# A change to a kernel

A Trainium2 kernel in Tile. Each change is traced through the code before it is run; then its result is given, and at the end why.

## The inputs

From the reference program:

~~~python
D_MODEL = 1024
BATCH = 1
SEQ = 1024
DEPTH = 1
DEC_BATCH = 1
DEC_SEQ = 64
PAST_LEN = 1024
CHUNK = 64
MLP_CHUNK = 128
D_MIX = D_MODEL
D_GMLP = D_MIX // 2
D_POOL = D_MIX - D_GMLP
GMLP_HEADS = 8
GMLP_HEAD_DIM = D_GMLP // GMLP_HEADS
POOL_WINDOWS = (2, 4, 8, 16)
POOL_GROUPS = len(POOL_WINDOWS)
POOL_GROUP_DIM = D_POOL // POOL_GROUPS
POOL_HIST = max(POOL_WINDOWS) - 1
D_IN_PROJ = 2 * D_GMLP + D_POOL
D_FF = ((8 * D_MODEL + 3 * 256 - 1) // (3 * 256)) * 256
EPS = 1e-6
kernel_name = "hybrid_gmlp_pool_streaming_encoder_step"
_drawn_inputs = setup_inputs
def setup_inputs(seed: int = 0) -> dict:
    key = jax.random.key(seed)
    ks = jax.random.split(key, 17)
    f32 = jnp.float32
    def nrm(k, shape, scale):
        return jax.random.normal(k, shape, f32) * scale
    def gain(k, shape):
        return 1.0 + 0.05 * jax.random.normal(k, shape, f32)
    return {
        'x_prompt': nrm(ks[0], (BATCH, SEQ, D_MODEL), 1.0),
        'x_sample': nrm(ks[1], (DEC_BATCH, DEC_SEQ, D_MODEL), 1.0),
        'state_pool': nrm(ks[2], (DEPTH, DEC_BATCH, POOL_HIST, D_POOL), 1.0),
        'g_mix': gain(ks[3], (DEPTH, D_MODEL)),
        'w_in': nrm(ks[4], (DEPTH, D_MODEL, D_IN_PROJ), D_MODEL ** -0.5),
        'g_v': gain(ks[5], (DEPTH, D_GMLP)),
        'w_spatial': nrm(ks[6], (DEPTH, GMLP_HEADS, MLP_CHUNK, MLP_CHUNK), MLP_CHUNK ** -0.5),
        'b_spatial': gain(ks[7], (DEPTH, GMLP_HEADS, MLP_CHUNK)),
        'w_pool': nrm(ks[8], (DEPTH, POOL_GROUPS, POOL_GROUP_DIM, POOL_GROUP_DIM), POOL_GROUP_DIM ** -0.5),
        'pool_scale': gain(ks[9], (DEPTH, D_POOL)),
        'g_branch': gain(ks[10], (DEPTH, D_MIX)),
        'w_out': nrm(ks[11], (DEPTH, D_MIX, D_MODEL), D_MIX ** -0.5),
        'g_ffn': gain(ks[12], (DEPTH, D_MODEL)),
        'w_gate': nrm(ks[13], (DEPTH, D_MODEL, D_FF), D_MODEL ** -0.5),
        'w_up': nrm(ks[14], (DEPTH, D_MODEL, D_FF), D_MODEL ** -0.5),
        'w_down': nrm(ks[15], (DEPTH, D_FF, D_MODEL), D_FF ** -0.5),
        'g_final': gain(ks[16], (D_MODEL,)),
    }
def setup_inputs(seed=0):
    import zlib
    import numpy as np
    out = dict(_drawn_inputs(seed))
    spreads = {}
    factors = {'b_spatial': 2.825}
    for name, (base, spread) in spreads.items():
        noise = np.random.default_rng([zlib.crc32(name.encode()), seed]).standard_normal(out[name].shape)
        drawn = base * np.exp(spread * noise) if base else spread * noise
        out[name] = __import__('jax').numpy.asarray(drawn.astype(out[name].dtype))
    for name, factor in factors.items():
        out[name] = (out[name] * factor).astype(out[name].dtype)
    return out
~~~

## The kernel

This version passes the check below.

~~~python
from contextlib import ExitStack
from functools import partial
import concourse.bass as bass
import concourse.tile as tile
from concourse import mybir
from concourse.masks import make_identity
from concourse._compat import with_exitstack
F32 = mybir.dt.float32
F32R = mybir.dt.float32r
AF = mybir.ActivationFunctionType
ALU = mybir.AluOpType
P = 128
D = 1024
KT = 8
S1 = 64
S0 = 1024
T = S1 + S0
NB = 9
HALF = 512
NF = 22
GROUPS = (4, 4, 3)
HIST = 15
EPS = 1e-6
AHEAD = 2
WARM = 9
EARLY = 3
Q = 272
CH = ((0, 364), (364, 726), (726, 1088))
XW = HIST + S1 + HIST + S0
XP = HIST + S1 + HIST
def tok0(b):
    return 0 if b == 0 else S1 + P * (b - 1)
def rows(b):
    return S1 if b == 0 else P
@with_exitstack
def encoder_kernel(ctx: ExitStack, tc: tile.TileContext, xT, w_in, w_out, w_gu, w_down,
                   w_spT, w_pool, hist, vec, g_rows, yT, hist_p, hist_s, v_s):
    nc = tc.nc
    const = ctx.enter_context(tc.tile_pool(name="const", bufs=1))
    big = ctx.enter_context(tc.tile_pool(name="big", bufs=1))
    raws = ctx.enter_context(tc.tile_pool(name="raws", bufs=3))
    ring = ctx.enter_context(tc.tile_pool(name="ring", bufs=3))
    tmps = ctx.enter_context(tc.tile_pool(name="tmps", bufs=5))
    dram = ctx.enter_context(tc.tile_pool(name="dram", bufs=1, space=bass.MemoryType.DRAM))
    psum = tc.alloc_tile_pool(name="psum", bufs=8, space=bass.MemoryType.PSUM)
    def bank():
        return psum.tile([P, 512], F32, tag="ps", name="ps")
    def tmp():
        return tmps.tile([P, 2 * Q], F32, tag="t", name="t")[:, 0:512]
    def tmp2():
        return tmps.tile([P, 2 * Q], F32, tag="t", name="t")
    def raw_tile(shape):
        return raws.tile(shape, F32, tag="raw", name="raw")
    def ring_pair(shape):
        hi = ring.tile(shape, F32R, tag="rh", name="rh", padded_shape=None)
        lo = ring.tile(shape, F32R, tag="rl", name="rl", padded_shape=None)
        return hi, lo
    def f(ap):
        return ap.bitcast(F32)
    def passes(ps, pairs, first=True, last=True):
        n = 3 * len(pairs)
        i = 0
        for (wh, wl), (xh, xl) in pairs:
            for a, b in ((wh, xh), (wh, xl), (wl, xh)):
                nc.tensor.matmul(ps, a, b, start=first and i == 0, stop=last and i == n - 1)
                i += 1
    idle = big.tile([P, 512], F32R, tag="Ah", name="idle")
    nc.vector.memset(idle.bitcast(F32), 0.0)
    ps = bank()
    for _ in range(WARM):
        nc.tensor.matmul(ps, idle[:, 0:P], idle, start=True, stop=True)
    vec_sb = const.tile([P, 44], F32, name="vec_sb")
    nc.sync.dma_start(vec_sb, vec)
    g_mix, g_ffn, g_fin, g_br = (vec_sb[:, 8 * i:8 * i + 8] for i in range(4))
    p_scale = vec_sb[:, 32:36]
    b_sp = vec_sb[:, 36:44]
    ident = const.tile([P, P], F32, name="ident")
    ones = const.tile([P, 1], F32, name="ones")
    nc.vector.memset(ones, 1.0)
    nc.scalar.copy(ident[:, 0:1], ones)
    make_identity(nc, ident)
    mhalf = const.tile([P, NB], F32, name="mhalf")
    nc.vector.memset(mhalf, -0.5)
    rcnt = const.tile([P, HIST], F32, name="rcnt")
    for t in range(HIST):
        nc.gpsimd.memset(rcnt[:, t:t + 1], 1.0 / (t + 1))
    gv_b = big.tile([P, HALF], F32, tag="E", name="gv_b")
    ps_g = const.tile([P, 4], F32, name="ps_g")
    nc.vector.tensor_tensor(out=ps_g, in0=p_scale, in1=g_br[:, 4:8], op=ALU.mult)
    def rstd(sumsq, dim, name):
        ps = bank()
        for b in range(NB):
            nc.tensor.matmul(ps[:, b:b + 1], sumsq[:, tok0(b):tok0(b) + P], ones, start=True, stop=True)
        m = const.tile([P, NB], F32, name=f"m_{name}")
        nc.vector.tensor_scalar(out=m, in0=ps[:, 0:NB], scalar1=1.0 / dim, scalar2=EPS, op0=ALU.mult, op1=ALU.add)
        r = const.tile([P, NB], F32, name=f"r_{name}")
        nc.gpsimd.tensor_tensor(out=r, in0=m, in1=mhalf, op=ALU.pow)
        return r
    def over_tokens(r, out):
        for b0, b1 in ((0, 4), (4, 8), (8, 9)):
            ps = bank()
            at = tok0(b0)
            for b in range(b0, b1):
                n, o = rows(b), tok0(b) - at
                nc.tensor.transpose(ps[:, o:o + n], r[0:n, b:b + 1].to_broadcast([n, P]), ident[0:n, 0:n])
            n = tok0(b1 - 1) + rows(b1 - 1) - at
            nc.vector.tensor_copy(out[:, at:at + n], ps[:, 0:n])
    def pow_col(ss, dim, name):
        m = const.tile([P, 1], F32, name=f"m_{name}")
        nc.gpsimd.tensor_scalar(out=m, in0=ss, scalar1=1.0 / dim, scalar2=EPS, op0=ALU.mult, op1=ALU.add)
        r = const.tile([P, 1], F32, name=f"r_{name}")
        nc.gpsimd.tensor_tensor(out=r, in0=m, in1=mhalf[:, 0:1], op=ALU.pow)
        return r
    def load(src, shape):
        raw = raw_tile(shape)
        nc.sync.dma_start(raw, src)
        return raw
    def split(raw, hi, lo, gain=None, ks=None):
        if gain is not None and raw.shape[2] >= HALF:
            for k in ks or range(raw.shape[1]):
                nc.scalar.activation(hi[:, k], raw[:, k], AF.Copy, scale=gain[:, k:k + 1])
                nc.vector.scalar_tensor_tensor(out=lo[:, k], in0=raw[:, k], scalar=gain[:, k:k + 1],
                                               in1=f(hi[:, k]), op0=ALU.mult, op1=ALU.subtract)
            return
        if gain is not None:
            nc.vector.tensor_tensor(out=raw, in0=raw, in1=gain.unsqueeze(2).to_broadcast(list(raw.shape)), op=ALU.mult)
        nc.scalar.copy(hi, raw)
        nc.vector.tensor_tensor(out=lo, in0=raw, in1=f(hi), op=ALU.subtract)
    def block(src, shape, gain=None, tags=None):
        raw = load(src, shape)
        if tags is None:
            hi, lo = ring_pair(shape)
        elif callable(tags):
            hi, lo = tags()
        else:
            hi, lo = (big.tile(shape, F32R, tag=t, name="w" + t) for t in tags)
        split(raw, hi, lo, gain)
        return hi, lo
    stream, ready = [], []
    def prefetch(n):
        while stream and len(ready) < n:
            ready.append(block(*stream.pop(0)))
    def weights(ahead=AHEAD):
        prefetch(1 + ahead)
        return ready.pop(0)
    Hh = [big.tile([P, T], F32R, tag=f"Hh{k}", name=f"Hh{k}") for k in range(KT)]
    Hl = [big.tile([P, T], F32R, tag=f"Hl{k}", name=f"Hl{k}") for k in range(6)]
    Hl67 = big.tile([P, 2, T], F32R, tag="Hl67", name="Hl67")
    Hl += [Hl67[:, 0], Hl67[:, 1]]
    sqacc = big.tile([P, T], F32, tag="sq", name="sqx")
    def square_add(acc, x, c, first, scale=1.0):
        a, e = c
        if first:
            nc.scalar.activation(acc[:, a:e], x, AF.Square, scale=scale)
        else:
            t = tmp()
            nc.scalar.activation(t[:, 0:e - a], x, AF.Square, scale=scale)
            nc.gpsimd.tensor_tensor(out=acc[:, a:e], in0=acc[:, a:e], in1=t[:, 0:e - a], op=ALU.add)
    SH = [P, 2, HALF]
    SB8 = [P, KT, P]
    w_in_b = w_in[2].rearrange("a p b c -> (a p b c)").rearrange("(g p k c) -> g p k c", g=4, p=P, k=KT)
    order = (3, 2, 1, 0)
    utags = (None, None, None, ("R", "sq"))
    stream += [(w_in[0, kp], SH, g_mix[:, 2 * kp:2 * kp + 2], (f"B{kp}h", f"B{kp}l")) for kp in range(1, 4)]
    stream += [(w_in_b[g], SB8, g_mix) for g in order]
    stream += [(w_in[1, kp], SH, g_mix[:, 2 * kp:2 * kp + 2], utags[kp]) for kp in range(4)]
    stream += [(w_out[m], SB8, None) for _ in range(2) for m in range(KT)]
    first_tiles = (1, 2, 3, 4, 5, 6)
    vps = {b: bank() for b in first_tiles}
    def tok_pairs(w, ks, b):
        a = tok0(b)
        return [((Hh[k][:, a:a + P], Hl[k][:, a:a + P]), (w[k // 2][0][:, k % 2], w[k // 2][1][:, k % 2])) for k in ks]
    xr = [big.tile([P, 4, T], F32, tag=t, name="xr" + t) for t in ("C", "Al")]
    mid = tok0(5)
    wr = raw_tile(SH)
    vw = [tuple(big.tile(SH, F32R, tag=t, name="w" + t) for t in ("B0h", "B0l"))]
    for k in range(KT):
        raw = xr[k // 4][:, k % 4]
        parts = ((0, mid), (mid, T)) if k < 2 else ((0, T),)
        if k < 2:
            nc.sync.dma_start(wr[:, k], w_in[0, 0][:, k])
        for a, e in parts:
            nc.sync.dma_start(raw[:, a:e], xT[k][:, a:e])
        if k < 2:
            split(wr, *vw[0], g_mix[:, 0:2], (k,))
        for a, e in parts:
            nc.scalar.copy(Hh[k][:, a:e], raw[:, a:e])
            nc.vector.tensor_tensor(out=Hl[k][:, a:e], in0=raw[:, a:e], in1=f(Hh[k][:, a:e]), op=ALU.subtract)
        for c in CH:
            square_add(sqacc, raw[:, c[0]:c[1]], c, k == 0)
        if k % 2 and k < 6:
            vw.append(weights(0))
        for b in first_tiles:
            passes(vps[b], tok_pairs(vw, (k,), b), k == 0, k == KT - 1)
    nc.sync.dma_start(gv_b, g_rows[0].partition_broadcast(P))
    ps = bank()
    passes(ps, tok_pairs(vw, range(KT), 7))
    vps[7] = ps
    r1 = rstd(sqacc, D, "x")
    prefetch(2)
    Vh = big.tile([P, NB, HALF], F32R, tag="Ah", name="Vh")
    Vl = big.tile([P, NB, HALF], F32R, tag="Al", name="Vl")
    def v_evac(b, ps):
        g = tmp()
        nc.scalar.activation(g, ps, AF.Gelu, scale=r1[:, b:b + 1])
        ss = const.tile([P, 1], F32, name=f"ssv{b}")
        nc.scalar.activation(ps, g, AF.Square, accum_out=ss)
        r = pow_col(ss, HALF, f"v{b}")
        v = tmp()
        nc.vector.scalar_tensor_tensor(out=v, in0=g, scalar=r, in1=gv_b, op0=ALU.mult, op1=ALU.mult)
        if b == 0:
            nc.sync.dma_start(v_s, v[0:S1])
        nc.scalar.copy(Vh[:, b], v)
        nc.vector.tensor_tensor(out=Vl[:, b], in0=v, in1=f(Vh[:, b]), op=ALU.subtract)
    for b in first_tiles + (7,):
        v_evac(b, vps[b])
    for b in (8, 0):
        ps = bank()
        passes(ps, tok_pairs(vw, range(KT), b))
        v_evac(b, ps)
    R1 = big.tile([P, T], F32, tag="R", name="R1")
    over_tokens(r1, R1)
    sp_raw = load(w_spT, [P, 8, P])
    nc.vector.memset(sp_raw[S1:P, :, 0:S1], 0.0)
    Sh = big.tile([P, 8, P], F32R, tag="B0h", name="Sh")
    Sl = big.tile([P, 8, P], F32R, tag="B0l", name="Sl")
    split(sp_raw, Sh, Sl)
    SPB = big.tile([P, NB, HALF], F32, tag="C", name="SPB")
    def spatial():
        for h in range(8):
            for q in range(2):
                o = 64 * h + 32 * q
                ps = bank()
                out = ps[:, 0:NB * 32].rearrange("p (b c) -> p b c", c=32)
                passes(out, [((Sh[:, h], Sl[:, h]), (Vh[:, :, o:o + 32], Vl[:, :, o:o + 32]))])
                if q:
                    nc.vector.tensor_scalar(out=SPB[:, :, o:o + 32], in0=out, scalar1=b_sp[:, h:h + 1], scalar2=None,
                                            op0=ALU.add)
                else:
                    nc.scalar.activation(SPB[:, :, o:o + 32], out, AF.Identity, bias=b_sp[:, h:h + 1])
    YB = {}
    def h_pair(k, c):
        return Hh[k][:, c[0]:c[1]], Hl[k][:, c[0]:c[1]]
    def kt_pairs(w, c):
        return [((w[0][:, k], w[1][:, k]), h_pair(k, c)) for k in range(KT)]
    def pool_in(between=None):
        w = weights()
        out = []
        for c in CH:
            out.append(bank())
            passes(out[-1][:, 0:c[1] - c[0]], kt_pairs(w, c))
            if between and c == CH[0]:
                between()
        return out
    def pool_x(i, g, banks):
        x = X[:, i % 2]
        nc.vector.memset(x[:, HIST + S1:XP], 0.0)
        nc.sync.dma_start(x[:, 0:HIST], hist[g])
        for c, ps in zip(CH, banks):
            for a, e, o in ((0, S1, HIST), (S1, T, HIST + HIST)):
                a, e = max(a, c[0]), min(e, c[1])
                if a < e:
                    nc.vector.tensor_tensor(out=x[:, o + a:o + e], in0=ps[:, a - c[0]:e - c[0]], in1=R1[:, a:e], op=ALU.mult)
        nc.sync.dma_start(hist_p[g], x[:, XW - HIST:XW])
        nc.sync.dma_start(hist_s[g], x[:, S1:S1 + HIST])
    def pool_d(i, g):
        x = X[:, i % 2]
        s = x
        for j in range(g + 1):
            o = X[:, 2 + j % 2]
            w = 1 << j
            lo = 2 * w - 1
            nc.vector.tensor_tensor(out=o[:, lo:XW], in0=s[:, lo:XW], in1=s[:, lo - w:XW - w], op=ALU.add)
            s = o
        w = 2 << g
        o = X[:, 2 + (g + 1) % 2]
        nc.vector.scalar_tensor_tensor(out=o[:, HIST:XW], in0=s[:, HIST:XW], scalar=1.0 / w, in1=x[:, HIST:XW],
                                       op0=ALU.mult, op1=ALU.subtract)
        n = w - 1
        nc.vector.tensor_tensor(out=o[:, XP:XP + n], in0=s[:, XP:XP + n], in1=rcnt[:, 0:n], op=ALU.mult)
        nc.vector.tensor_tensor(out=o[:, XP:XP + n], in0=o[:, XP:XP + n], in1=x[:, XP:XP + n], op=ALU.subtract)
        dh = big.tile([P, T], F32R, tag=f"B{g}h", name="dh")
        dl = big.tile([P, T], F32R, tag=f"B{g}l", name="dl")
        for a, e, at in ((0, S1, HIST), (S1, T, XP)):
            src = o[:, at:at + e - a]
            nc.scalar.copy(dh[:, a:e], src)
            nc.vector.tensor_tensor(out=dl[:, a:e], in0=src, in1=f(dh[:, a:e]), op=ALU.subtract)
        return dh, dl
    def pool_mm(i):
        g, d = order[i], ds[i]
        y = Y32[i]
        for c in CH:
            ps = bank()[:, 0:c[1] - c[0]]
            passes(ps, [((Ph[:, g], Pl[:, g]), (d[0][:, c[0]:c[1]], d[1][:, c[0]:c[1]]))])
            nc.scalar.copy(y[:, c[0]:c[1]], ps)
            square_add(sqb, ps, c, i == 0, p_scale[:, g:g + 1])
    def pool_norm(g, d, y):
        yh, yl = d
        nc.vector.scalar_tensor_tensor(out=y, in0=y, scalar=ps_g[:, g:g + 1], in1=RB, op0=ALU.mult, op1=ALU.mult)
        nc.scalar.copy(yh, y)
        nc.vector.tensor_tensor(out=yl, in0=y, in1=f(yh), op=ALU.subtract)
        YB[g] = (yh, yl)
    banks = pool_in()
    wp_raw = load(w_pool, [P, 4, P])
    PP = big.tile([P, 2, 4, P], F32R, tag="E", name="PP")
    Ph, Pl = PP[:, 0], PP[:, 1]
    split(wp_raw, Ph, Pl)
    spatial()
    X = big.tile([P, 4, XW], F32, tag="Ah", name="X")
    Y3 = big.tile([P, 4, T], F32, tag="Al", name="Y3")
    Y32 = [Y3[:, 0], Y3[:, 1], Y3[:, 2], X[:, 0, 0:T]]
    sqb = Y3[:, 3]
    ds = {}
    for i, g in enumerate(order):
        if i:
            banks = pool_in(partial(pool_mm, i - 2) if i > 1 else None)
        pool_x(i, g, banks)
        ds[i] = pool_d(i, g)
    uw = [weights(0) for _ in range(4)]
    ya = {}
    def u_tile(b):
        ps = bank()
        passes(ps, tok_pairs(uw, range(KT), b))
        u = tmp()
        nc.scalar.activation(u, ps, AF.Gelu, scale=r1[:, b:b + 1])
        return u, ps
    def ya_tile(b, u, ps):
        nc.vector.tensor_tensor(out=u, in0=u, in1=SPB[:, b], op=ALU.mult)
        ss = const.tile([P, 1], F32, name=f"ssa{b}")
        nc.scalar.activation(ps, u, AF.Square, accum_out=ss)
        ya[b] = u, pow_col(ss, HALF, f"a{b}")
    def ya_norm(b):
        u, r = ya[b]
        nc.vector.scalar_tensor_tensor(out=u, in0=u, scalar=r, in1=gb_b, op0=ALU.mult, op1=ALU.mult)
        ya[b] = u
    Yh = Yl = None
    def ya_transpose(b):
        n, a = rows(b), tok0(b)
        ps = bank()
        for k in range(4):
            nc.tensor.transpose(ps[:, k * P:k * P + n], ya[b][0:n, k * P:(k + 1) * P], ident[0:n, 0:n])
        v = ps.rearrange("p (k t) -> p k t", k=4)[:, :, 0:n]
        nc.scalar.copy(Yh[:, :, a:a + n], v)
        nc.vector.tensor_tensor(out=Yl[:, :, a:a + n], in0=v, in1=f(Yh[:, :, a:a + n]), op=ALU.subtract)
    def u_next(b):
        ya_tile(b, *u_tile(b))
    u_next(0)
    pool_mm(2)
    u_next(1)
    u_next(2)
    pool_mm(3)
    gb_b = big.tile([P, HALF], F32, tag="E", name="gb_b")
    nc.sync.dma_start(gb_b, g_rows[1].partition_broadcast(P))
    u_next(3)
    rb = rstd(sqb, HALF, "b")
    u_next(4)
    RB = X[:, 1, 0:T]
    over_tokens(rb, RB)
    for i, g in enumerate(order):
        pool_norm(g, ds[i], Y32[i])
    Yh = big.tile([P, 4, T], F32R, tag="Ah", name="Yh")
    Yl = big.tile([P, 4, T], F32R, tag="Al", name="Yl")
    for b in range(5, NB):
        ya_norm(b - 5)
        ya_transpose(b - 5)
        u_next(b)
    for b in range(NB - 5, NB):
        ya_norm(b)
    ya_transpose(NB - 5)
    ya_transpose(NB - 4)
    psum.release()
    psum2 = ctx.enter_context(tc.tile_pool(name="psum2", bufs=4, space=bass.MemoryType.PSUM, reuse_waits="tile"))
    def bank2():
        return psum2.tile([P, 2, 512], F32, tag="ps", name="ps")
    def bank():
        return bank2()[:, 0]
    def tokens(ap, x):
        return ap[:, 2 * Q * x:2 * Q * (x + 1)]
    def quarter(c):
        return c * Q, (c + 1) * Q
    def pair(ap):
        return ap.rearrange("p (n t) -> p n t", n=2)
    def sub(o, a, b):
        nc.vector.tensor_tensor(out=o, in0=a, in1=b, op=ALU.subtract)
    def add(o, a, b):
        nc.vector.tensor_tensor(out=o, in0=a, in1=b, op=ALU.add)
    BLOCKS = [(i, o, min(P, 2 * Q - o)) for i, o in enumerate(range(0, 2 * Q, P))]
    def stat(sums, dim, name):
        ps = bank()
        for i, o, n in BLOCKS:
            for k, (a, at) in enumerate(sums):
                nc.tensor.matmul(ps[0:n, i:i + 1], a[:, at + o:at + o + n], ones, start=k == 0, stop=k == len(sums) - 1)
        q = len(BLOCKS)
        m = const.tile([P, q], F32, name=f"m_{name}")
        r = const.tile([P, q], F32, name=f"r_{name}")
        for i, j, n in ((0, q - 1, P), (q - 1, q, BLOCKS[-1][2])):
            nc.vector.tensor_scalar(out=m[0:n, i:j], in0=ps[0:n, i:j], scalar1=1.0 / dim, scalar2=EPS,
                                    op0=ALU.mult, op1=ALU.add)
            nc.gpsimd.tensor_tensor(out=r[0:n, i:j], in0=m[0:n, i:j], in1=mhalf[0:n, i:j], op=ALU.pow)
        return r
    def row(r, out):
        R = bank2().rearrange("p a t -> p (a t)")
        for i, o, n in BLOCKS:
            nc.tensor.transpose(R[:, o:o + n], r[0:n, i:i + 1].to_broadcast([n, P]), ident[0:n, 0:n])
        nc.vector.tensor_copy(out, R[:, 0:2 * Q])
    x1d = dram.tile([KT, P, T], F32, name="x1d")
    wod = dram.tile([KT, 2, P, KT * P], F32, name="wod")
    X0 = big.tile([P, KT, 2, Q], F32, tag="C", name="X0")
    X1a = big.tile([P, 4, 2, Q], F32, tag="E", name="X1a")
    X1b = big.tile([P, 4, 2, Q], F32, tag="Hl67", name="X1b")
    XA, XB = (X0[:, 0:4], X1a), (X0[:, 4:8], X1b)
    sq2 = big.tile([P, T], F32, tag="sq", name="sq2")
    sums = [[(sq2, 2 * Q * x)] for x in range(2)]
    def w_half(w, x):
        ps = bank2()
        for n in range(2):
            a, e = quarter(2 * x + n)
            passes(ps[:, n, 0:Q], [((w[0][:, 4 + g], w[1][:, 4 + g]), (YB[g][0][:, a:e], YB[g][1][:, a:e])) for g in order]
                   + [((w[0][:, k], w[1][:, k]), (Yh[:, k, a:e], Yl[:, k, a:e])) for k in range(4)])
        return ps[:, :, 0:Q]
    def load_x(m, x):
        t = tmp2()
        nc.sync.dma_start(t, tokens(xT[m], x))
        return t
    def out_evac(m, x, xr, ps):
        o = (XA if m < 4 else XB)[x][:, m % 4]
        add(o, ps, pair(xr))
        o = o.rearrange("p n t -> p (n t)")
        nc.sync.dma_start(tokens(x1d[m], x), o)
        if m < KT - 2:
            square_sum(sq2, o, x, m == 0)
        else:
            sums[x].append((square(o), 0))
    def square(v):
        t = tmp2()
        nc.scalar.activation(t, v, AF.Square)
        return t
    def square_sum(acc, v, x, first):
        a = tokens(acc, x)
        if first:
            nc.scalar.activation(a, v, AF.Square)
        else:
            t = tmp2()
            nc.scalar.activation(t, v, AF.Square)
            nc.gpsimd.tensor_tensor(out=a, in0=a, in1=t, op=ALU.add)
    R0 = [(big.tile([P, 4, Q], F32R, tag=f"Hh{c}", name=f"R0h{c}"),
           big.tile([P, 4, Q], F32R, tag=f"Hl{c}" if c < 6 else "Hh7", name=f"R0l{c}")) for c in range(7)]
    R1 = []
    def make_R1():
        h = big.tile([P, 4, 4, Q], F32R, tag="Ah", name="R1h")
        l = big.tile([P, 4, 4, Q], F32R, tag="Al", name="R1l")
        R1.extend((h[:, c], l[:, c]) for c in range(4))
        R1.extend((big.tile([P, 4, Q], F32R, tag=f"B{c}h", name=f"R1h{c + 4}"),
                   big.tile([P, 4, Q], F32R, tag=f"B{c}l", name=f"R1l{c + 4}")) for c in range(3))
    RR = (R0, R1)
    B11, T3, B21, B22, T1, T2, T4 = range(7)
    SEQ = (B11, T1, T2, B21, T3, B22, T4)
    def prep(x):
        r = stat(sums[x], D, f"f{x}")
        yield
        R = tmp2()
        row(r, R)
        A, B = XA[x], XB[x]
        b11, b12, b21, b22 = A[:, :, 0], A[:, :, 1], B[:, :, 0], B[:, :, 1]
        def norm(m):
            v = (A if m < 4 else B)[:, m % 4]
            nc.vector.scalar_tensor_tensor(out=v, in0=v, scalar=g_ffn[:, m:m + 1], in1=pair(R),
                                           op0=ALU.mult, op1=ALU.mult)
        def put(c, v):
            h, l = RR[x][c]
            nc.scalar.copy(h, v)
            sub(l, v, f(h))
        for m in range(4):
            norm(m)
        put(B11, b11)
        yield
        sub(b11, b12, b11)
        put(T1, b11)
        yield
        for m in range(4, 8):
            norm(m)
        sub(b12, b12, b22)
        sub(b11, b22, b11)
        put(T2, b11)
        yield
        put(B21, b21)
        sub(b11, b21, b11)
        yield
        put(T3, b12)
        yield
        put(B22, b22)
        yield
        put(T4, b11)
    f_free, w_free = [], []
    stream_w, loaded, made, left = [], [], [], [0]
    def load_w():
        while stream_w and len(f_free) >= 3:
            src, n = stream_w.pop(0)
            slots = [f_free.pop(0) for _ in range(3)]
            F = [slot[:, :, 0:n] for slot in slots]
            nc.sync.dma_start(F[0][:, 0], src[0])
            nc.sync.dma_start(F[2], src[2:4].rearrange("q p c -> p q c"))
            nc.sync.dma_start(F[1][:, 1], src[1])
            loaded.append((F, n, slots))
    def steps():
        while True:
            load_w()
            (F0, F1, F3), n, slots = loaded.pop(0)
            def put(F, k=2):
                slot = w_free.pop(0)
                h, l = (t[:, 0:k, 0:n] for t in slot)
                nc.scalar.copy(h, F[:, 0:k])
                sub(l, F[:, 0:k], f(h))
                made.append((h, l, slot))
            add(F0[:, 1], F3[:, 1], F3[:, 0])
            put(F0)
            yield
            sub(F1[:, 0], F0[:, 1], F0[:, 0])
            put(F1)
            yield
            sub(F0[:, 0], F3[:, 1], F0[:, 0])
            sub(F0[:, 1], F1[:, 1], F1[:, 0])
            put(F0)
            yield
            put(F3, 1)
            give(f_free, slots)
            load_w()
            yield
    retired = []
    def give(free, slots):
        free.extend(slots)
        for fr in (f_free, w_free):
            fr[:] = [slot for slot in fr if id(slot) not in retired]
    step = steps()
    def fill():
        while w_free and left[0]:
            left[0] -= 1
            next(step)
    def products(n, xs, after, between=None, keep=None, kept=None):
        x0, x1 = xs[0], xs[-1] + 1
        banks = {}
        for c, b, half, what in ((B11, "a", 0, "p1"), (T1, "c", 1, "p5"), (T2, "a", 0, "u2"), (B21, "b", 1, "p2"),
                                 (T3, "a", 0, "u3"), (B22, "c", 1, "p53"), (T4, "a", 0, "c21")):
            fill()
            wh, wl, slot = (made if kept is None else kept)[0]
            start = b not in banks
            if start:
                banks[b] = bank2()
            ps = banks[b]
            K = n // P
            for x in xs:
                xh, xl = RR[x][c]
                i = 0
                for k in range(K):
                    for w, v in ((wh, xh), (wh, xl), (wl, xh)):
                        nc.tensor.matmul(ps[:, x, 0:Q], w[:, half, k * P:(k + 1) * P], v[:, k],
                                         start=start and i == 0, stop=i == 3 * K - 1, skip_group_check=True)
                        i += 1
            if half or what == "c21":
                if keep is None:
                    give(w_free, [(made if kept is None else kept).pop(0)[2]])
                else:
                    keep.append(made.pop(0))
            after(what, ps[:, x0:x1, 0:Q])
            if between:
                between(c)
    def grab(ps, xs):
        t = tmp2()[:, 0:Q * len(xs)].rearrange("p (x t) -> p x t", t=Q)
        nc.scalar.copy(t, ps)
        return t
    gd = dram.tile([NF // 2, 7, P, 2, Q], F32, name="gd")
    G = [None, None]
    def gu_unit(j, xs, between=None, **how):
        if j % 2 == 0 and how.get("kept") is None:
            G[:] = [big.tile([P, 2, 2, Q], F32, tag=t, name="G") for t in ("B3h", "B3l")]
        g = G[j % 2]
        g1, g2 = (g[:, n, xs[0]:xs[-1] + 1] for n in range(2))
        s = {}
        def after(what, ps):
            if what in ("p1", "p5", "u2", "u3"):
                s[what] = grab(ps, xs)
            if what == "p2":
                add(s["p1"], ps, s["p1"])
                nc.scalar.activation(s["p1"], s["p1"], AF.Silu)
            if what == "u3":
                add(s["u3"], s["u3"], s["p5"])
            if what == "p53":
                add(s["u2"], ps, s["u2"])
                nc.scalar.activation(s["u2"], s["u2"], AF.Silu)
            if what == "c21":
                nc.vector.tensor_tensor(out=g1, in0=ps, in1=s["p1"], op=ALU.mult)
                nc.vector.tensor_tensor(out=g2, in0=s["u3"], in1=s["u2"], op=ALU.mult)
        products(HALF, xs, after, between, **how)
    def g_operands(p, xs):
        a, e = xs[0], xs[-1] + 1
        G1, G2 = (g[:, :, a:e] for g in G)
        G3 = big.tile([P, 2, 2, Q], F32, tag="sq", name="G3")[:, :, a:e]
        t4 = tmp2().rearrange("p (x t) -> p x t", x=2)[:, a:e]
        def store(c, v, n=2):
            nc.sync.dma_start(gd[p, c:c + n, :, a:e].rearrange("c p x t -> p c x t"), v)
        sub(G3[:, 0], G1[:, 1], G1[:, 0])
        sub(G1[:, 1], G1[:, 1], G2[:, 1])
        store(B11, G1)
        sub(G3[:, 1], G2[:, 1], G3[:, 0])
        store(B21, G2)
        sub(t4, G2[:, 0], G3[:, 1])
        store(T1, G3)
        store(T4, t4.unsqueeze(1), 1)
    SPLIT, LATER = 2, 6
    units = [(j, (0,)) for j in range(SPLIT)] + [(j, (0, 1)) for j in range(SPLIT, NF)]
    units[LATER:LATER] = [(j, (1,)) for j in range(SPLIT)]
    MP = range(KT // 2)
    downs, base, off = [], 0, 0
    for gi, J in enumerate(GROUPS):
        size = 4 * P * J * P
        src = [w_down[off + q * size:off + (q + 1) * size].rearrange("(q p c) -> q p c", q=4, p=P) for q in range(4)]
        downs.append((base, J, src))
        base, off = base + J, off + 4 * size
    stream_w += [(w_gu[j], HALF) for j, _ in units]
    for _, J, src in downs:
        stream_w += [(src[q], J * P) for q in MP]
    left[0] = 4 * len(stream_w)
    kept = []
    def keep(w):
        for hl, t in enumerate(w):
            nc.sync.dma_start(wod[len(kept), hl], f(t).rearrange("p k c -> p (k c)"))
        kept.append(w)
    def reload(m):
        w = ring_pair(SB8)
        for hl, t in enumerate(w):
            nc.sync.dma_start(f(t).rearrange("p k c -> p (k c)"), wod[m, hl])
        return w
    again = []
    xrs = [load_x(0, 0)]
    for m in range(KT):
        w = weights(min(AHEAD, KT - 1 - m))
        keep(w)
        xrs.append(load_x((m + 1) % KT, (m + 1) // KT))
        ps = w_half(w, 0)
        if m < 3:
            ya_transpose(NB - 3 + m)
        out_evac(m, 0, xrs.pop(0), ps)
        if m >= KT - 2:
            again.append(reload(m - KT + 2))
    pieces = prep(0)
    for m in range(KT):
        w = again.pop(0)
        if m + 1 < KT:
            xrs.append(load_x(m + 1, 1))
        ps = w_half(w, 1)
        out_evac(m, 1, xrs.pop(0), ps)
        next(pieces, None)
        if m + 2 < KT:
            again.append(reload(m + 2))
        if m == 1:
            f_free += [raws.tile([P, 2, HALF], F32, tag="raw", name="F") for _ in range(3)]
            load_w()
        if m >= KT - 3:
            w_free.append((ring.tile([P, 2, HALF], F32R, tag="rh", name="Wh"),
                           ring.tile([P, 2, HALF], F32R, tag="rl", name="Wl")))
            fill()
    for _ in pieces:
        pass
    make_R1()
    f_free.append(big.tile([P, 2, HALF], F32, tag="R", name="F"))
    pieces = prep(1)
    def g_load(c, base, J, x):
        h, l = (t[:, 0:J] for t in RR[x][c])
        nc.sync.dma_start(f(l), gd[base:base + J, c, :, x].rearrange("j p t -> p j t"))
    def g_split(c, J, x):
        h, l = (t[:, 0:J] for t in RR[x][c])
        nc.scalar.copy(h, f(l))
        sub(l, f(l), f(h))
    def g_next(base, J, x):
        def between(c):
            g_load(c, base, J, x)
            g_split(c, J, x)
        return between
    for i, (j, xs) in enumerate(units):
        if i == SPLIT:
            e = big.tile([P, 2, 2, HALF], F32, tag="E", name="F")
            c = big.tile([P, 4, 2, HALF], F32, tag="C", name="F")
            wx = big.tile([P, 2, 2, HALF], F32R, tag="Hl67", name="W")
            extra = [e[:, 0], e[:, 1]] + [c[:, n] for n in range(4)]
            f_free += extra
            extra_w = (wx[:, 0], wx[:, 1])
            w_free.append(extra_w)
        if i == len(units) - 5:
            retired[:] = [id(slot) for slot in extra]
            give(f_free, [])
        if i < len(units) - 1:
            gu_unit(j, xs, lambda c: next(pieces, None))
        else:
            kept = []
            gu_unit(j, (0,), g_next(0, GROUPS[0], 0), keep=kept)
            gu_unit(j, (1,), g_next(0, GROUPS[0], 1), kept=kept)
        if j % 2:
            g_operands(j // 2, xs)
    acc = [None] * KT
    def acc_load(m):
        nc.sync.dma_start(acc[m], x1d[m])
    def acc_tiles():
        c = big.tile([P, 4, T], F32, tag="C", name="accC")
        e = big.tile([P, 2, T], F32, tag="E", name="accE")
        acc[0:6] = [c[:, 0], c[:, 1], c[:, 2], c[:, 3], e[:, 0], e[:, 1]]
        for m in range(6):
            acc_load(m)
    def acc_last():
        retired[:] = [id(extra_w)]
        give(w_free, [(big.tile([P, 2, HALF], F32R, tag="B3h", name="Wh"),
                       big.tile([P, 2, HALF], F32R, tag="B3l", name="Wl"))])
    def acc_rest():
        l = big.tile([P, 2, T], F32, tag="Hl67", name="accL")
        acc[6:8] = [l[:, 0], l[:, 1]]
        for m in (6, 7):
            acc_load(m)
    def down_unit(q, J, xs, between=None, **how):
        s = {}
        def at(m, n):
            return acc[2 * q + m].rearrange("p (x n t) -> p x n t", x=2, n=2)[:, xs[0]:xs[-1] + 1, n]
        def more(m, n, v):
            add(at(m, n), v, at(m, n))
        def after(what, ps):
            if what in ("p1", "p5", "u2", "u3"):
                s[what] = grab(ps, xs)
            if what == "p2":
                more(0, 0, ps)
                more(0, 0, s["p1"])
            if what == "u3":
                more(1, 1, s["u3"])
                more(1, 1, s["p5"])
            if what == "p53":
                more(0, 1, ps)
                more(0, 1, s["u2"])
            if what == "c21":
                more(1, 0, ps)
        products(J * P, xs, after, between, **how)
    def finish(x, last):
        r = stat([(sq3, 2 * Q * x)] + [(t, 0) for t in last], D, f"o{x}")
        yield
        R = tmp2()
        row(r, R)
        for m in range(KT):
            v = tokens(acc[m], x)
            nc.vector.scalar_tensor_tensor(out=v, in0=v, scalar=g_fin[:, m:m + 1], in1=R, op0=ALU.mult, op1=ALU.mult)
            (nc.sync if m % 2 else nc.scalar).dma_start(tokens(yT[m], x), v)
            yield
    acc_tiles()
    sq3 = None
    for gi, (base, J, _) in enumerate(downs):
        final = gi == len(downs) - 1
        if final:
            sq3 = big.tile([P, T], F32, tag="sq", name="sq3")
        for q in MP:
            if 0 < q < MP[-1]:
                down_unit(q, J, (0, 1))
            elif q < MP[-1] or not final:
                kept = []
                for x, how in enumerate((dict(keep=kept), dict(kept=kept))):
                    nxt = g_next(*downs[gi + 1][0:2], x) if q else None
                    down_unit(q, J, (x,), nxt, **how)
                if gi == 0 and q == 0:
                    acc_last()
            if gi == 0 and q == 1:
                acc_rest()
            if final and q < MP[-1]:
                for m in (2 * q, 2 * q + 1):
                    for x in range(2):
                        square_sum(sq3, tokens(acc[m], x), x, m == 0)
    kept, q = [], MP[-1]
    down_unit(q, J, (0,), keep=kept)
    done = finish(0, [square(tokens(acc[m], 0)) for m in (2 * q, 2 * q + 1)])
    down_unit(q, J, (1,), lambda c: next(done, None), kept=kept)
    for _ in done:
        pass
    for _ in finish(1, [square(tokens(acc[m], 1)) for m in (2 * q, 2 * q + 1)]):
        pass
def kernel(**inputs):
    import numpy as np
    import concourse.bacc as bacc
    from concourse.bass_utils import run_bass_kernel_spmd
    a = {k: np.asarray(v) for k, v in inputs.items()}
    x = np.concatenate([a["x_sample"].reshape(S1, D), a["x_prompt"].reshape(S0, D)], axis=0)
    w_in = a["w_in"][0].reshape(KT, P, 3, HALF)
    uvx = {1: w_in[:, :, 0], 0: w_in[:, :, 1], 2: w_in[:, :, 2]}
    parts = [np.ascontiguousarray(uvx[i].reshape(4, 2, P, HALF).transpose(0, 2, 1, 3)) for i in (0, 1)]
    parts.append(np.ascontiguousarray(uvx[2].reshape(KT, P, 4, P).transpose(2, 1, 0, 3)).reshape(parts[0].shape))
    def blocks(w):
        n = w.shape[1] // P
        return np.ascontiguousarray(w.reshape(KT, P, n, P).transpose(2, 1, 0, 3))
    def cols(v):
        return v.reshape(-1, P).T
    def quads(w):
        q = w.reshape(2, 2, 4, P, NF, P).transpose(4, 0, 1, 3, 2, 5)
        return np.ascontiguousarray(np.stack([q[:, 0, 0], q[:, 0, 1], q[:, 1, 1], q[:, 1, 0]], axis=1)).reshape(NF, 4, P, HALF)
    wd = a["w_down"][0].reshape(NF // 2, 2, P, KT // 2, 2, P)
    downs, base = [], 0
    for J in GROUPS:
        q = wd[base:base + J].transpose(3, 4, 1, 2, 0, 5)
        q = np.stack([q[:, 0, 0], q[:, 0, 1], q[:, 1, 1], q[:, 1, 0]], axis=1)
        downs.append(np.ascontiguousarray(q).reshape(-1))
        base += J
    arrays = {
        "xT": np.ascontiguousarray(x.T).reshape(KT, P, T),
        "w_in": np.stack(parts),
        "w_out": blocks(a["w_out"][0]),
        "w_gu": quads(np.stack([a["w_gate"][0], a["w_up"][0]])),
        "w_down": np.concatenate(downs),
        "w_spT": np.ascontiguousarray(a["w_spatial"][0].transpose(2, 0, 1)),
        "w_pool": np.ascontiguousarray(a["w_pool"][0].transpose(1, 0, 2)),
        "hist": np.ascontiguousarray(a["state_pool"].reshape(HIST, HALF).T).reshape(4, P, HIST),
        "vec": np.ascontiguousarray(np.concatenate(
            [cols(a["g_mix"]), cols(a["g_ffn"]), cols(a["g_final"]), cols(a["g_branch"]), cols(a["pool_scale"]),
             a["b_spatial"][0].T], axis=1)),
        "g_rows": np.stack([a["g_v"].reshape(HALF), a["g_branch"].reshape(D)[:HALF]]),
    }
    outs = {"yT": (KT, P, T), "hist_p": (4, P, HIST), "hist_s": (4, P, HIST), "v_s": (S1, HALF)}
    nc = bacc.Bacc("TRN2", target_bir_lowering=False, num_devices=1, dynamic_dma_scratch_size=1024)
    args = [nc.dram_tensor(f"in_{k}", list(v.shape), mybir.dt.from_np(v.dtype), kind="ExternalInput").ap() for k, v in arrays.items()]
    args += [nc.dram_tensor(f"out_{k}", list(s), F32, kind="ExternalOutput").ap() for k, s in outs.items()]
    with tile.TileContext(nc) as tc:
        encoder_kernel(tc, *args)
    got = run_bass_kernel_spmd(nc, [{f"in_{k}": v for k, v in arrays.items()}], core_ids=[0]).results[0]
    y = np.ascontiguousarray(got["out_yT"].reshape(D, T).T)
    def hist_out(n):
        return np.ascontiguousarray(got[n].reshape(HALF, HIST).T).reshape(1, 1, HIST, HALF)
    return (np.ascontiguousarray(y[S1:]).reshape(1, S0, D), np.ascontiguousarray(y[:S1]).reshape(1, S1, D),
            hist_out("out_hist_p"), hist_out("out_hist_s"), got["out_v_s"].reshape(1, 1, S1, HALF))
~~~

## The check

Each version is built for the chip and then run in the instruction-level simulator with its race detector on. The run must end, and the outputs must be finite and agree with the reference within bounds. A version can fail by a data race, a semaphore race, a deadlock, NaN or inf, wrong values, a read of memory that it has not written, or a refusal by the build. The simulator fills memory that was never written with NaN and refuses most reads of bytes that still belong to an earlier tile. Tile gives a tile its slot at its first write; tiles of one tag take their slots in the order in which the code first writes them, while other ready work may be reordered; a deadlock over slots is found when the kernel is built.

## Change 1, to the kernel above

~~~diff
--- before.py
+++ after.py
@@ -23,7 +23,7 @@
 EPS = 1e-6
 AHEAD = 2
 WARM = 9
-EARLY = 3
+FILL = range(1, 8)
 Q = 272
 CH = ((0, 364), (364, 726), (726, 1088))
 XW = HIST + S1 + HIST + S0
@@ -447,8 +447,7 @@
            big.tile([P, 4, Q], F32R, tag=f"Hl{c}" if c < 6 else "Hh7", name=f"R0l{c}")) for c in range(7)]
     R1 = []
     def make_R1():
-        h = big.tile([P, 4, 4, Q], F32R, tag="Ah", name="R1h")
-        l = big.tile([P, 4, 4, Q], F32R, tag="Al", name="R1l")
+        h, l = (t.rearrange("p c (k t) -> p c k t", k=4) for t in (Yh, Yl))
         R1.extend((h[:, c], l[:, c]) for c in range(4))
         R1.extend((big.tile([P, 4, Q], F32R, tag=f"B{c}h", name=f"R1h{c + 4}"),
                    big.tile([P, 4, Q], F32R, tag=f"B{c}l", name=f"R1l{c + 4}")) for c in range(3))
@@ -571,7 +570,7 @@
     gd = dram.tile([NF // 2, 7, P, 2, Q], F32, name="gd")
     G = [None, None]
     def gu_unit(j, xs, between=None, **how):
-        if j % 2 == 0 and how.get("kept") is None:
+        if j % 2 == 0 and "kept" not in how:
             G[:] = [big.tile([P, 2, 2, Q], F32, tag=t, name="G") for t in ("B3h", "B3l")]
         g = G[j % 2]
         g1, g2 = (g[:, n, xs[0]:xs[-1] + 1] for n in range(2))
@@ -606,9 +605,9 @@
         sub(t4, G2[:, 0], G3[:, 1])
         store(T1, G3)
         store(T4, t4.unsqueeze(1), 1)
-    SPLIT, LATER = 2, 6
-    units = [(j, (0,)) for j in range(SPLIT)] + [(j, (0, 1)) for j in range(SPLIT, NF)]
-    units[LATER:LATER] = [(j, (1,)) for j in range(SPLIT)]
+    LATER = 6
+    units = [(0, (0,), 0), (1, (0,), 1), (1, (1,), 2)] + [(j, (0, 1), 0) for j in range(2, NF)]
+    units.insert(LATER, (0, (1,), 0))
     MP = range(KT // 2)
     downs, base, off = [], 0, 0
     for gi, J in enumerate(GROUPS):
@@ -616,7 +615,7 @@
         src = [w_down[off + q * size:off + (q + 1) * size].rearrange("(q p c) -> q p c", q=4, p=P) for q in range(4)]
         downs.append((base, J, src))
         base, off = base + J, off + 4 * size
-    stream_w += [(w_gu[j], HALF) for j, _ in units]
+    stream_w += [(w_gu[j], HALF) for j, _, how in units if how < 2]
     for _, J, src in downs:
         stream_w += [(src[q], J * P) for q in MP]
     left[0] = 4 * len(stream_w)
@@ -652,17 +651,25 @@
         next(pieces, None)
         if m + 2 < KT:
             again.append(reload(m + 2))
-        if m == 1:
+        if m == 0:
             f_free += [raws.tile([P, 2, HALF], F32, tag="raw", name="F") for _ in range(3)]
-            load_w()
+            f_free.append(big.tile([P, 2, HALF], F32, tag="R", name="F"))
+            once = [(Yh[:, k:k + 2, 0:HALF], Yl[:, k:k + 2, 0:HALF]) for k in (0, 2)]
+            retired[:] = [id(slot) for slot in once]
+            w_free += once
+        if m in FILL:
+            fill()
         if m >= KT - 3:
             w_free.append((ring.tile([P, 2, HALF], F32R, tag="rh", name="Wh"),
                            ring.tile([P, 2, HALF], F32R, tag="rl", name="Wl")))
             fill()
     for _ in pieces:
         pass
+    wc = big.tile([P, 2, 2, 2, HALF], F32R, tag="C", name="W")
+    c_pairs = [(wc[:, i, 0], wc[:, i, 1]) for i in range(2)]
+    w_free += c_pairs
+    fill()
     make_R1()
-    f_free.append(big.tile([P, 2, HALF], F32, tag="R", name="F"))
     pieces = prep(1)
     def g_load(c, base, J, x):
         h, l = (t[:, 0:J] for t in RR[x][c])
@@ -676,25 +683,35 @@
             g_load(c, base, J, x)
             g_split(c, J, x)
         return between
-    for i, (j, xs) in enumerate(units):
-        if i == SPLIT:
+    gx = dram.tile([P, 2, Q], F32, name="gx")
+    kept = []
+    for i, (j, xs, how) in enumerate(units):
+        if i == 3:
+            for _ in pieces:
+                pass
             e = big.tile([P, 2, 2, HALF], F32, tag="E", name="F")
-            c = big.tile([P, 4, 2, HALF], F32, tag="C", name="F")
             wx = big.tile([P, 2, 2, HALF], F32R, tag="Hl67", name="W")
-            extra = [e[:, 0], e[:, 1]] + [c[:, n] for n in range(4)]
+            extra = [e[:, 0], e[:, 1]]
             f_free += extra
             extra_w = (wx[:, 0], wx[:, 1])
             w_free.append(extra_w)
         if i == len(units) - 5:
-            retired[:] = [id(slot) for slot in extra]
+            retired[:] = [id(slot) for slot in extra + c_pairs]
             give(f_free, [])
-        if i < len(units) - 1:
-            gu_unit(j, xs, lambda c: next(pieces, None))
+        if i == LATER:
+            gu_unit(j, xs)
+            nc.sync.dma_start(G[1][:, :, 1], gx)
+            g_operands(0, xs)
+        elif i == 2:
+            gu_unit(j, xs, lambda c: next(pieces, None), kept=kept)
+            nc.sync.dma_start(gx, G[1][:, :, 1])
+        elif i < len(units) - 1:
+            gu_unit(j, xs, lambda c: next(pieces, None), **(dict(keep=kept) if how else {}))
         else:
             kept = []
             gu_unit(j, (0,), g_next(0, GROUPS[0], 0), keep=kept)
             gu_unit(j, (1,), g_next(0, GROUPS[0], 1), kept=kept)
-        if j % 2:
+        if j % 2 and how < 2:
             g_operands(j // 2, xs)
     acc = [None] * KT
     def acc_load(m):
~~~

### Trace

1. The hunks in order.
 - `EARLY` goes and `FILL = range(1, 8)` comes in.
 - `make_R1` views the live `Yh`, `Yl` (tags Ah, Al) instead of new tiles.
 - `gu_unit` allocates `G` when j is even and `"kept" not in how`.
 - `units` become triples, with (1,(1,),2) as third entry and (0,(1,),0) inserted at `LATER = 6`.
 - `stream_w` skips entries with how 2.
 - The F slots (raw, R) arrive at m == 0. Two retired weight pairs `once` in `Yh`/`Yl` enter `w_free`, and `fill()` runs for m in FILL.
 - After `prep(0)`, `wc` on tag C gives two weight pairs.
 - The unit loop starts its extras at i == 3, uses DRAM `gx`, and treats i == LATER and i == 2 specially.

2. `once` against the second `w_half` pass. Do the weights overwrite live tokens? `once` covers `Yh[:, k:k + 2, 0:HALF]`, tokens 0 to 511. `w_half(w, 1)` reads quarters 2 and 3, tokens 544 to 1087. Of the two `w_half` passes, only `w_half(w, 0)`, in the loop that ends before, reads tokens 0 to 543. The `ya_transpose` writes end at m = 2 of that first loop. The accesses are on one tile, so Tile orders write after read. Shapes match: [P,2,512] in F32R, as for the ring slots.

3. Slot walk.
 - m = 0: `f_free` = raw0, raw1, raw2, R; `w_free` = once0, once1.
 - m = 1: `fill()` loads unit 0 into the three raws. Two steps consume once0 and once1, and `w_free` is empty.
 - m = 2 to 4: nothing.
 - m = 5: one ring pair, step 3.
 - m = 6: one ring pair, step 4. `give(f_free, slots)` makes four free F slots, and `load_w` takes R, raw0, raw1 for unit 1.
 - m = 7: a ring pair makes unit 1's first operand.
 - Then the two `c_pairs` make its second and third.
 
 `retired` holds once, and the filter in `give` meets an empty `w_free` at m = 6, so nothing is lost early. `loaded.pop(0)` always finds an entry.

4. Tag R at m == 0: do older readers remain? Its former holders are the first `R1`, last read in `pool_x`, and the u weight of `utags[3]`, last read in `u_tile(8)`. Both are traced before the output projection. Tag C: `X0` serves x = 0 only, and `for _ in pieces: pass` has exhausted `prep(0)` before `wc` is written. `wc` is 2·2·2·512·4 = 16384 bytes, below `X0`'s 17408.

5. Does `prep(1)` overwrite once while unit 0 still reads it? `R1[0..3]` are `Yh[:, 0..3]`. Unit 0 uses once0 in B11 and T1, and once1 in T2 and B21. The generator's nexts are:
 - after B11, stat;
 - after T1, put B11 into `Yh[:,0]`;
 - after T2, put T1 into the B0 tags;
 - after B21, put T2 into the B1 tags;
 - after T3, put B21 into `Yh[:,2]`;
 - after B22, put T3 into `Yh[:,1]`;
 - after T4, put B22 into `Yh[:,3]`.
 
 Every write is traced after the last matmul on its weight pair, so the dependency runs the right way. T4 follows in unit 1, before i = 2 reads x = 1.

6. Weight starvation at keep. Unit 0 returns ring5 and ring6, and the once pairs are dropped. Unit 1's four operands are ring7, c0, c1, ring5; ring6 takes the first operand of j = 2. At i = 1 `keep` holds four slots while `made` still has j = 2's first. At i = 2 `kept` returns them. There is no empty `made` and no wait cycle.

7. `units` written out. The base list is index 0 (0,(0,)), 1 (1,(0,)), 2 (1,(1,)), 3 j=2, 4 j=3, 5 j=4, 6 j=5, and so on. `units.insert(LATER, (0, (1,), 0))` with 6 puts the entry between j=4 and j=5. In the old list the first six entries were j = 0 to 5, so the insertion fell between whole pairs. Does a split pair matter?

8. Follow `G`.
 - i = 5, j = 4: even, so `G[:] = [big.tile(...)]` takes new B3h, B3l tiles, and `g1`, `g2` fill `G[0]` for x = 0, 1.
 - i = 6, j = 0, xs = (1,): `gu_unit(j, xs)` passes no how, j is even, `"kept" not in how` is true. `G[:]` is replaced again by new tiles on the same tags with bufs 1. The unit writes `G[0][:, n, 1:2]` only, and `nc.sync.dma_start(G[1][:, :, 1], gx)` fills only x = 1 of `G[1]`. `g_operands(0, (1,))` touches a:e = 1:2 and is itself consistent.
 - i = 7, j = 5: odd, no allocation. It writes `G[1]` for both x, then `g_operands(2, (0, 1))` runs.

9. In that call `G1, G2 = (g[:, :, a:e] for g in G)` has a:e = 0:2, and `sub(G3[:, 0], G1[:, 1], G1[:, 0])` reads `G[0][:, :, 0]`. No instruction has written that half of the new tile since its slot was taken at i = 6. The bytes still belong to the j = 4 tile, whose products were never turned into operands. The x = 1 half holds block j = 0's product. Does any line restore j = 4? None does: `gx` keeps only j = 1, and `G` holds only the latest pair.

10. Can something in the build come first? j = 4's tile is last accessed at i = 5, so its slot frees normally for i = 6 and no deadlock arises. `gx` [P,2,Q] matches the [P,2,Q] slice `G[1][:, :, 1]` in both DMAs. i = 2's store of `gx` comes after the only write of that slice, because `g_operands(0, (0,))` at i = 1 touches x = 0 only.

11. Remaining places. `e` and `wx` at i == 3 follow exhaustion of `pieces`, so `X1a` and `X1b` are dead. `c_pairs` retire at i = 19 of 24, and the few operands made in them are consumed within two units, before `accC`. `stream_w` has 23 entries, one per weight set actually consumed.

12. Weighing. The reuse of `Yh`, the slot counts and tag C hold. The insertion index splits the pair j = 4, 5, and `G` is replaced between them on every schedule. The first symptom should be the subtraction at i = 7 reading the unwritten x = 0 half of the new `G[0]`, bytes left from another tile. Wrong values would follow only if that read were let through.

Verdict before the run: it reads memory that it has not written, or goes out of bounds (chance of passing: 4 in 100).

### Result

The version read memory that it had not written, or went out of bounds.

~~~text
RuntimeError: Attempt to read data for sbuf tensor G_3809 (id: 351) accessed memory that's potentially conflicting with
  - G_3606 (line 574, id: 346)
~~~

## Trying a fix

Steps 7 to 9 found this fault. G_3809 (id 351) is likely the G[0] allocated by the inserted unit, and G_3606 (line 574, id 346) the replaced j = 4 tile. LATER = 6 must move to a boundary between whole pairs: 7, immediately before j = 6.

~~~diff
--- before.py
+++ after.py
@@ -606,5 +606,5 @@
         store(T1, G3)
         store(T4, t4.unsqueeze(1), 1)
-    LATER = 6
+    LATER = 7
     units = [(0, (0,), 0), (1, (0,), 1), (1, (1,), 2)] + [(j, (0, 1), 0) for j in range(2, NF)]
     units.insert(LATER, (0, (1,), 0))
~~~

At 7 the inserted unit follows j = 5, whose operands are already formed, and j = 6 then allocates its own G pair. The x = 1 operands still combine the inserted product with gx. Weights follow units, so 23 gate sets stay aligned, and no tile grows. Retirement remains at index 19, leaving four F and four weight slots. A later fault hidden by the stopped run is the remaining risk, but the tail slot counts appear sufficient. Chance of passing: 90 in 100.

The patched version passed the check.

The pass confirms the cure in the simulator, not on a chip: at 7 the split unit falls between j = 5 and j = 6, and each G pair is consumed, or its half saved to `gx`, before its replacement. The cure adds no ordering rule and keeps the rest of the change; the split x = 1 unit merely runs one unit later. Index 5, between j = 3 and j = 4, is also a pair boundary, but was not run.

## Why change 1 failed

The deciding rule, that the simulator refuses most reads of bytes that still belong to an earlier tile, comes from the check's text.

On a chip (not run), the code puts j = 0 data, already altered in place by `g_operands(0, (1,))`, in block 4's x = 1 half, so the results would be wrong there too.

The trace in hindsight. The verdict before the run was right, and by the real cause: steps 7 to 9 decided it, and they hold on the deciding point, the unwritten x = 0 half.

Step 11 is false in "`stream_w` has 23 entries". The units give 23, and three groups of four add 12 down entries, so it has 35. The verdict did not rest on it. Step 9's "The x = 1 half holds block j = 0's product" is exact only for n = 0: at i = 6 `sub(G1[:, 1], G1[:, 1], G2[:, 1])` had already altered n = 1 in place; the verdict did not rest on that either.

These numbers recount: 24 units, retirement at i = 19, 16384 against 17408 bytes, tokens 544 to 1087. The patched version keeps the `once`, tag C and weight-slot lines, so its pass bears out the conclusions of steps 2 to 6 in the simulator only.

To carry over. When a list of work units gains or loses entries, recount any fixed insertion index and write out the neighbours. Check that no unit which replaces a shared pair of tiles falls between the unit that fills half of the pair and the one that consumes both, unless that half is saved first and loaded back, as `gx` does for j = 1.
